# A change to a kernel

A Trainium2 kernel in raw Bass. Each change is traced through the code before it is run; then its result is given, and at the end why.

## The inputs

From the reference program:

~~~python
D_MODEL = 1024
BATCH = 1
SEQ = 256
DEPTH = 2
HEAD_DIM = 64
ATT_HEADS = D_MODEL // 128
ATT_WIDTH = ATT_HEADS * HEAD_DIM
DILATED_CONFIGS = ((128, 1), (512, 4), (2048, 16))
BLOCK = 128
ROPE_THETA = 10000.0
RWKV_HEAD = 64
RWKV_HEADS = D_MODEL // 128
RWKV_WIDTH = RWKV_HEADS * RWKV_HEAD
DECAY_LORA = 64
AAA_LORA = 64
GATE_LORA = 128
RWKV_COLS = 3 * RWKV_WIDTH + DECAY_LORA + AAA_LORA + GATE_LORA
GMLP_CHUNK = 128
GMLP_GROUPS = 8
GMLP_WIDTH = D_MODEL // 2
GMLP_GROUP_DIM = GMLP_WIDTH // GMLP_GROUPS
N_BRANCH = 3
IN_COLS = 3 * ATT_WIDTH + RWKV_COLS + 2 * GMLP_WIDTH + N_BRANCH * D_MODEL
D_FF = 2816
CONV_WIDTH = 3
RMS_EPS = 1e-6
LN_EPS = 1e-5
GN_EPS = 64e-5
N_HEADS = 8
KV_HEADS = 2
GROUP = N_HEADS // KV_HEADS
Q_DIM = N_HEADS * HEAD_DIM
KV_DIM = KV_HEADS * HEAD_DIM
WINDOW = 128
NUM_BUCKETS = 32
MAX_DISTANCE = 128
CONV_DIM = 512
CONV_WIDTH_2 = 31
N_BRANCHES = 2
GATE_DIM = N_BRANCHES * D_MODEL
PLE_DIM = 256
NEG_INF = -1e9
def setup_inputs(seed=0):
    out = dict(first_inputs(seed))
    for name, value in second_inputs(seed + 1).items():
        if name != "x":
            out[name + "_2"] = value
    return out
def setup_inputs(seed=0):
    import zlib
    import numpy as np
    out = dict(_drawn_inputs(seed))
    spreads = {}
    factors = {'norm_mix': 3.244,
     'rwkv_w_up': 8.0,
     'rwkv_a0': 8.0,
     'rwkv_k_k': 6.893,
     'rwkv_k_a': 5.451,
     'rwkv_gn_w': 8.0,
     'rwkv_gn_b': 8.0,
     'gmlp_ln_g': 8.0,
     'gmlp_ln_b': 8.0,
     'gmlp_b_s': 6.561,
     'ffn_conv_b': 8.0,
     'rel_bias_2': 8.0,
     'norm_ffn1_2': 5.476,
     'norm_mix_2': 6.201,
     'q_norm_2': 8.0,
     'k_norm_2': 8.0,
     'sink_2': 8.0,
     'conv_b_2': 12.279,
     'conv_ln_g_2': 20.535,
     'conv_ln_b_2': 20.197,
     'norm_ffn2_2': 6.141,
     'norm_pe_2': 64.0}
    for name, (base, spread) in spreads.items():
        noise = np.random.default_rng([zlib.crc32(name.encode()), seed]).standard_normal(out[name].shape)
        drawn = base * np.exp(spread * noise) if base else spread * noise
        out[name] = __import__('jax').numpy.asarray(drawn.astype(out[name].dtype))
    for name, factor in factors.items():
        out[name] = (out[name] * factor).astype(out[name].dtype)
    return out
~~~

## The kernel

This version passes the check below. Parts that the changes do not touch are left out, as marked.

~~~python
import math
from contextlib import ExitStack
import numpy as np
import concourse.bass as bass
from concourse import mybir
from concourse.alu_op_type import AluOpType as ALU
ACT = mybir.ActivationFunctionType
AX = mybir.AxisListType
F32 = mybir.dt.float32
F32R = mybir.dt.float32r
MUL, ADD, SUB, MAX, MIN = ALU.mult, ALU.add, ALU.subtract, ALU.max, ALU.min
S = 256
D = 1024
KD = 8
FF = 2816
KF = 22
L = 2
BT = 8
FIRST = 16
# ... lines 20 to 27 stand in the diff
CB = BT * 128
RAW, HL, RAWA = 7, 5, 2
U0 = 16512
KB = 1024
I_RWKV = 1536
# ... lines 33 to 37 left out
PAR2 = [("norm_ffn1_2", 8), ("norm_mix_2", 8), ("q_norm_2", 1), ("k_norm_2", 1), ("conv_w_2", 124),
# ... lines 39 to 41 left out
def par_columns():
    at, n = {}, 0
# ... lines 44 to 48 left out
        at[name, 0] = (n, w)
# ... lines 50 to 55 left out
CSTC = {}
# ... lines 57 to 91 left out
    return np.ascontiguousarray(np.concatenate([c[n] for n, _ in CST], axis=1).astype(np.float32))
# ... lines 93 to 106 left out
    return oh, np.ascontiguousarray(np.repeat(valid, 8, axis=0)), flip
class Signal:
    def __init__(self, handle, step=1):
        self.handle, self.step, self.n, self.at = handle, step, 0, {}
# ... lines 111 to 113 left out
    def then_inc(self, sig, *names, frees=None):
        sig.n += sig.step
        for name in names:
            sig.at[name] = sig.n
        if frees is not None:
            self.banks.freed[frees] = (sig, names[0])
        if self.instruction is not None:
            self.instruction.then_inc(sig.handle, sig.step)
# ... lines 122 to 126 left out
        self.last, self.turn = [None] * len(self.aps), {}
    def take(self, pool, use):
        n = self.turn[pool] = (self.turn.get(pool, -1) + 1) % len(pool)
        before, self.last[pool[n]] = self.last[pool[n]], use
        self.of[use] = pool[n]
        return before
# ... lines 133 to 137 left out
    def wait_ge(self, sig, name=None):
        if name is None:
            v = sig.n
        else:
            assert self.e is None or name in sig.at, name
            v = sig.at.get(name, 0)
        if v > self.seen.get(id(sig), 0):
            self.seen[id(sig)] = v
            if self.e is not None:
                self.e.wait_ge(sig.handle, v)
# ... lines 148 to 151 left out
    def mm(self, out, l, r, start, stop):
        return self.done(lambda e: e.matmul(out, l, r, start=start, stop=stop, skip_group_check=True))
# ... lines 154 to 156 left out
    def tt(self, out, a, b, op):
        return self.done(lambda e: e.tensor_tensor(out, a, b, op))
# ... lines 159 to 183 left out
    def act(self, out, in_, f, bias=None, scale=1.0, acc=None):
        kw = {}
        if bias is not None:
            kw["bias"] = bias
        if acc is not None:
            kw["accum_out"] = acc
        return self.done(lambda e: e.activation(out, in_, f, scale=scale, **kw))
class Flow:
# ... lines 192 to 197 left out
    def tick(self):
        for name in reversed(list(self.sides)):
            if next(self.sides[name], "end") == "end":
                del self.sides[name]
    def tiles(self, n):
        for _ in range(n):
            self.n += 1
            if self.n % BT == 0:
                self.at_block(self.n // BT - 1)
                self.tick()
    def chain(self, name, steps, step, first=False):
        g = self.steps(steps, step)
        if first:
            self.sides = {name: g, **self.sides}
        else:
            self.sides[name] = g
# ... lines 214 to 224 left out
    def finish(self, name):
# ... lines 226 to 248 left out
def rwkv_steps(l):
# ... lines 250 to 253 left out
    for c in range(2):
# ... lines 255 to 259 left out
        s += [("u1", c), "next", ("u12", c), "next", ("u2", c), "next", ("y", c), "next"]
    return s + [("centre",), "next", ("var",), "next", ("out",), ("ys1",)]
def att1_steps(l):
    return [("scores", 0), "next", ("scores", 1), ("flag", ("qk free", l)), ("max", 0), "next", ("exp", 0), ("max", 1), "next",
            ("divide", 0), ("exp", 1), "next", ("divide", 1), "next", "next", ("turn", 0), "next", ("until", ("ys free", l)), ("out", 0),
            ("turn", 1), "next", ("out", 1)]
def att2_steps(l):
    s = ["next", "next"]
    for p in range(2):
        s += [("scores", p), "next", ("max", p)] + [("out", 0)] * p
        s += ["next", ("exp", p), "next", ("divide", p), "next", "next", ("turn", p), "next"]
    return s + [("out", 1)]
# ... lines 272 to 287 stand in the diff
def main_order():
    s = []
    for l in range(L):
# ... lines 291 to 300 left out
        s += [("qk", l, p) for p in range(4)] + [("v", l), ("attention1", l)]
        s += [("branch2", l, p) for p in range(4)] + [("flag", ("ys free", l)), ("until", ("qk free", l))]
        s += [("gate", l, 1, p) for p in range(4)] + [("finish", ("att1", l))]
        s += [("branch0", l, m) for m in range(8)] + [("finish", ("rwkv", l)), ("pause if", (l, 2))]
        s += [("branch1", l, p) for p in range(4)] + [("pause", False), ("need", l, 2), ("out half", l), ("pause if", (l, 4))]
        s += [("wout", l, p) for p in range(4)] + [("need", l, 3), ("need", l, 4), ("norm2", l), ("slow", True)]
# ... lines 307 to 315 stand in the diff
        s += [("ple", l, m) for m in range(8)]
    return s
ORDER = main_order()
MAIN, WIDE, GEN, ONE, STAT = (0, 1, 3), (0, 1, 4, 5, 6, 7), (4, 5, 6, 7), (2,), (3,)
CONV, ATT2 = (4,), (5, 6, 7, 2)
# ... lines 321 to 323 left out
def build(nc, T):
    ctx = ExitStack()
    order = []
    with ctx:
        cur = [U0]
        def place(name, cols, dt=F32, at=None, parts=128):
            if at is None:
                at = cur[0]
# ... lines 332 to 351 left out
        def un(a, n):
            return ar[:, a * 256:(a + n) * 256]
        def alias(name, a, n, dt=F32R):
            return place(name, n * 256, dt, at=base + a * KB)
        def t256(ap, k):
            return ap[k] if isinstance(ap, list) else ap[:, k * 256:(k + 1) * 256]
        def t512(ap, k):
            return ap[:, k * 512:(k + 1) * 512]
        def halves(ap, n):
            return [t256(ap, 2 * k) for k in range(n)], [t256(ap, 2 * k + 1) for k in range(n)]
        def C(name):
            a, w = CSTC[name]
            return cst[:, a:a + w]
        def P(name, l=0, j=0, n=1):
            a, w = PARC[name, l]
            return par[:, a + j:a + j + n]
# ... lines 368 to 378 left out
        ps = Banks([b[:, :] for b in bank])
        statb, adab = bank[3][:, :], bank[2][:, :]
        signals = []
        def signal(name, step=1):
            signals.append(Signal(ctx.enter_context(nc.semaphore(name)), step))
            return signals[-1]
        pe_main, v_main, a_main, g_main = (signal(f"{e}_main") for e in ("pe", "dve", "act", "pool"))
        pe_rw, v_rw, a_rw, g_rw = (signal(f"{e}_rwkv") for e in ("pe", "dve", "act", "pool"))
        pe_at, v_at, a_at, g_at = (signal(f"{e}_attention") for e in ("pe", "dve", "act", "pool"))
        pe_cv, v_cv, a_cv = (signal(f"{e}_conv") for e in ("pe", "dve", "act"))
# ... lines 389 to 395 left out
        d_crow, d_par0, d_par, d_cst0, d_cst1, d_cst, d_lora, d_small, d_b2, d_scr, d_p, d_pp, d_pq, d_out = (
# ... lines 397 to 455 left out
        qk, sw = un(0, 8), un(8, 4)
# ... lines 457 to 469 left out
        oneh, relb, vmask, fb = un(97, 2), un(99, 1), un(100, 2), un(102, 2)
        flip = un(61, 1)[:, 0:128]
        ftmp2 = [un(97 + 2 * i, 2) for i in range(4)]
        gated = [un(89, 2), un(91, 2)]
        qr, sq = un(0, 5), un(6, 5)
        Vt2 = un(5, 1)
        Cb = ar[:, 11 * 256:11 * 256 + 4 * 286].rearrange("p (m t) -> p m t", m=4)
        gA, gC = un(73, 8), un(89, 8)
        rcol = sml[:, 176:178]
        S_ = un(28, 8).rearrange("p (s T k) -> p s T k", s=4, T=2)
        S8 = S_.rearrange("p s T k -> p (s T) k")
# ... lines 481 to 487 stand in the diff
        def v4(ap):
            return ap.rearrange("p (m T) -> p m T", m=4)
# ... lines 490 to 493 left out
        def tensor_program(e):
            pe = Line(e, ps)
            def take(pool, use):
                before = ps.take(pool, use)
                if before in ps.freed:
                    pe.wait_ge(*ps.freed[before])
                return ps(use)
            f = Flow(nothing, nothing)
            def tile(keys):
                b, i = divmod(f.n, BT)
                n = len(keys)
                assert i + n <= BT
                if e is None:
                    order.extend(keys)
                pe.wait_ge(v_main, ("lo", b))
                f.n += n
                cols = slice(i * 128, (i + n) * 128)
                return hi[b % HL][:, cols], lo[b % RAW][:, cols], [("block", b)] if i + n == BT else []
# ... lines 512 to 518 left out
            def start():
                pairs = Z_PAIRS[0]
                outs = [take(Z_START, ("z", 0, p)) for p in pairs]
                for k in range(KD):
                    for n, p in enumerate(pairs):
                        for j in range(2):
                            w, ends = plain_tile(("w_in", 0, k, ("c", I_RWKV + (2 * p + j) * 128)))
# ... lines 526 to 534 left out
            def proj(out, name, l, m, x, nk=KD, end=()):
                xh, xl, ready = x
                for k in range(nk):
                    wh, wl, ends = tile([(name, l, k, m)])
# ... lines 539 to 547 left out
            def pair(pool, use, name, l, cols, x, nk=KD):
# ... lines 549 to 551 left out
            def first_pairs(pool, uses, name, l, cols, x):
                xh, xl, ready = x
                outs = [take(pool, use) for use in uses]
                for k in range(KD):
                    for o, use, ms in zip(outs, uses, cols):
                        for j, m in enumerate(ms):
                            wh, wl, ends = tile([(name, l, k, m)])
# ... lines 559 to 568 left out
            def wide(name, l, x, outs, turns, nk=KD, ready=None):
                banks = {}
                for k, n in turns:
# ... lines 572 to 574 left out
                    wh, wl, ends = tile([(name, l, k, ("c", m))])
# ... lines 576 to 586 left out
            def token_rows(pools, uses, name, l, col, x, width):
                xh, xl, ready = x
                outs = [take(pool, use)[:, 0:width * 128] for pool, use in zip(pools, uses)]
                for k in range(KD):
                    wh, wl, ends = tile([(name, l, k, ("c", col + 128 * i)) for i in range(width)])
# ... lines 592 to 848 left out
            def attention2(l):
                def step(what, p):
                    if what == "scores":
                        for j in range(2):
                            o = [take(ATT2, ("s", l, p, g, j)) for g in range(2)]
                            pe.wait_ge(v_main, ("k norm", l))
                            for c in range(2):
                                for g in range(2):
                                    rows = slice(64 * g, 64 * g + 64)
                                    at = (2 * p + j) * 256 + c * 128
                                    i = pe.mm(t256(o[g], c), qr[rows, at:at + 128], qr[rows, 1024:1280], True, True)
                                    if c:
                                        i.then_inc(pe_at, ("s", l, p, g, j))
                    elif what == "turn":
                        for s in range(4):
                            o = take(ATT2, ("turn2", l, p, s))
                            pe.wait_ge(a_at, ("p2", l, p))
                            for a in range(2):
                                for c in range(2):
                                    i = pe.tp(o[:, a * 256 + c * 128:a * 256 + c * 128 + 128],
                                              S_[:, s, c, a * 128:(a + 1) * 128], C("ident"))
                            i.then_inc(pe_at, ("turn2", l, p, s))
                    elif what == "out":
                        o = take(ATT2, ("att2", l, p))
                        pe.wait_ge(a_at, ("turn2", l, p, 3))
                        pe.wait_ge(a_main, ("v2", l, 1))
                        for j in range(2):
                            for a in range(2):
                                for g in range(2):
                                    i = pe.mm(o[64 * g:64 * g + 64, j * 256:(j + 1) * 256],
                                              Vt2[:, a * 128 + 64 * g:a * 128 + 64 * g + 64], PT2[:, 2 * g + j, a, :],
                                              a == 0, a == 1)
# ... lines 881 to 899 stand in the diff
                    elif what == "var":
                        o = take(CONV, ("cvar", l))
                        pe.wait_ge(v_cv, ("csq total", l))
                        pe.mm(o[:, 0:256], C("ones"), t256(cy2, 0), True, True).then_inc(pe_cv, ("cvar", l))
# ... lines 904 to 906 left out
            def updates(kind, name, l, p, cols, x, ready, nk, together=False):
# ... lines 908 to 910 left out
                for k, j in turns:
# ... lines 912 to 914 left out
                    wh, wl, ends = tile([(name, l, k, cols[j])])
# ... lines 916 to 932 left out
            for item in ORDER:
# ... lines 934 to 995 left out
                elif what == "spatial":
                    l = q[0]
                    for c in range(2):
# ... lines 999 to 1002 left out
                        for m in range(4):
                            om = o[:, m * 128:(m + 1) * 128]
# ... lines 1005 to 1068 left out
                elif what == "f down":
                    i, l, p = q
                    updates(f"f down {i}", f"w_ffn{i}_out_2", l, p, [2 * p, 2 * p + 1], actw,
# ... lines 1072 to 1077 stand in the diff
                    if m == 0:
                        squares(("mx", l), ["sum", 6, 7])
                elif what == "rcol":
                    take(ONE, item)
                    pe.wait_ge(a_main, ("rs", ("mx", q[0])))
                    for c in range(2):
                        i = pe.mm(adab[:, c:c + 1], rs_t[0:1, c * 128:(c + 1) * 128], C("one")[0:1, 0:1], True, True)
                    i.then_inc(pe_main, item)
                elif what == "qkv":
                    l, p = q
                    pair(MAIN, item, "w_in_2", l, [("q", 2 * p), ("q", 2 * p + 1)] if p < 2 else [("c", 512)], h_in(("mx", l)))
                elif what == "v2":
                    token_rows((MAIN, MAIN), [(what, q[0], c) for c in range(2)], "w_in_2", q[0], 640, h_in(("mx", q[0])), 1)
                elif what == "qk norm":
                    l = q[0]
                    for p in range(3):
                        o = take(ATT2, (what, l, p))
                        pe.wait_ge(a_main, ("qk sq", l))
                        n = slice(p * 512, min(p * 512 + 512, 1280))
                        pe.mm(o[:, 0:n.stop - n.start], C("bom"), sq[:, n], True, True).then_inc(pe_main, (what, l, p))
                elif what == "attention2":
                    f.chain(("att2", q[0]), att2_steps(q[0]), attention2(q[0]))
# ... lines 1100 to 1113 left out
mw,
# ... lines 1115 to 1124 left out
        def vector_program(e):
# ... lines 1126 to 1130 left out
            def modulation(l, m, src):
                v.wait_ge(a_main, "c row")
                v.wait_ge(d_par0, "par0")
                at = l * 48 + m
# ... lines 1135 to 1184 left out
            def x_update(kind, l, m, o, use):
                norm, g, h, hl_ = next_norm(kind, l)
                x = t256(xT, m)
                for n, part in enumerate(o):
                    if n:
                        v.wait_ge(v_main, ("x part", norm, m))
                    last = n == len(o) - 1
# ... lines 1192 to 1422 left out
            def attention2(l):
                def step(what, p):
                    sk = P("sink_2", l, 4 * p, 4).unsqueeze(2).broadcast_to([128, 4, 2])
                    if what == "scores":
                        for j in range(2):
                            for g in range(2):
                                use = ("s", l, p, g, j)
                                v.wait_ge(pe_at, use)
                                v.wait_ge(a_main, ("bias2", 7))
                                v.stt(S_[:, 2 * g + j, :, :], ps(use).rearrange("p (T k) -> p T k", T=2), 0.125,
                                      bias2[:, 4 * g + 2 * p + j, :, :], MUL, ADD).then_inc(v_at, use, frees=use)
                    elif what == "max":
                        v.wait_ge(v_at, ("s", l, p, 1, 1))
                        v.reduce(mx2.rearrange("p (s T) -> p s T", s=4), S_, MAX).then_inc(v_at)
                        v.wait_ge(v_at)
                        v.tt(v4(mx2), v4(mx2), sk, MAX).then_inc(v_at)
                        v.wait_ge(v_at)
                        v.ts(nm2, mx2, -1.0, None, MUL).then_inc(v_at, ("max2", l, p))
                        v.wait_ge(v_at)
                        v.tt(v4(es2), v4(nm2), sk, ADD).then_inc(v_at, ("sink", l, p))
                    elif what == "divide":
                        v.wait_ge(a_at, ("exp2", l, p))
                        v.tt(rs2, rs2, es2, ADD).then_inc(v_at)
                        v.wait_ge(v_at)
                        v.recip(rs2, rs2).then_inc(v_at, ("divide2", l, p))
                    elif what == "out":
                        use = ("att2", l, p)
                        sl = slice(p * 512, (p + 1) * 512)
                        v.wait_ge(a_at, use)
                        v.tt(ysl[:, sl], ps(use), ysh[:, sl].bitcast(F32), SUB).then_inc(v_at, use, frees=use)
                return step
            def conv2(l):
                def w(m, j):
                    return P("conv_w_2", l, j * 4 + m)
                def step(what, *q):
                    if what == "taps":
                        pr, j0 = q
                        for j in range(j0, min(j0 + 2, CV)):
                            for m in (pr, pr + 1):
                                o = t256(cacc, m)
                                if j == 0:
                                    v.wait_ge(v_main, ("c", l, m))
                                    x = v.ts(o, Cb[:, m, 0:256], w(m, 0), P("conv_b_2", l, m), MUL, ADD)
                                else:
                                    v.wait_ge(v_cv, ("tap", l, m, j - 1))
                                    x = v.stt(o, Cb[:, m, j:j + 256], w(m, j), o, MUL, ADD)
                                x.then_inc(v_cv, ("tap", l, m, j))
# ... lines 1470 to 1476 stand in the diff
                            v.wait_ge(v_cv, ("conv sum", l, 2))
                            v.tt(cy2[:, 0:512], cacc[:, 0:512], cacc[:, 512:1024], ADD).then_inc(v_cv, ("conv half", l))
                            v.wait_ge(v_cv, ("conv half", l))
                            v.tt(cy2[:, 0:256], cy2[:, 0:256], cy2[:, 256:512], ADD).then_inc(v_cv, ("conv total", l))
                    elif what == "mean":
                        v.wait_ge(pe_cv, ("cmean", l))
                        v.stt(q4(cyc), bc(ps(("cmean", l))[:, 0:256], 1, [128, 4, 256]), -2.0, q4(cacc), MUL, ADD).then_inc(
                            v_cv, ("cmean", l), frees=("cmean", l))
                    elif what == "square":
                        v.wait_ge(a_cv, ("csq", l))
                        v.tt(cy2[:, 0:512], cy2[:, 0:512], cy2[:, 512:1024], ADD).then_inc(v_cv, ("csq half", l))
                        v.wait_ge(v_cv, ("csq half", l))
                        v.tt(cy2[:, 0:256], cy2[:, 0:256], cy2[:, 256:512], ADD).then_inc(v_cv, ("csq total", l))
                    elif what == "norm":
                        v.wait_ge(a_cv, ("crs", l))
                        v.tt(q4(cyc), q4(cyc), bc(cacc[:, 0:256], 1, [128, 4, 256]), MUL).then_inc(v_cv, ("cnorm", l))
                    elif what == "split":
                        for half in range(2):
                            sl = slice(half * 512, (half + 1) * 512)
                            v.wait_ge(a_cv, ("split", l, half))
                            v.tt(ycl[:, sl], cy2[:, sl], ych[:, sl].bitcast(F32), SUB).then_inc(v_cv, ("split", l, half))
                return step
            def rope(l, p):
# ... lines 1500 to 1502 left out
                v.tt(two(o), two(o), bc(C("cos"), 1, [128, 2, 256]), MUL).then_inc(v_main, ("cos", l, p))
                v.wait_ge(v_main, ("cos", l, p))
                v.wait_ge(g_main, ("sin", l, p))
                v.tt(o, o, s, ADD).then_inc(v_main, ("qk", l, p))
            def p_low(l):
                v.wait_ge(a_main, ("p", l))
                v.tt(pfl[:, :], pf, pfh[:, :].bitcast(F32), SUB).then_inc(v_main, ("p", l))
            def merge(name, l, m, h, low):
                v.wait_ge(a_main, (name, l, m))
                v.tt(t256(low, m), t256(merged, m), t256(h, m).bitcast(F32), SUB).then_inc(
# ... lines 1513 to 1524 left out
            for item in ORDER:
# ... lines 1526 to 1706 left out
                elif what == "f":
# ... lines 1708 to 1728 left out
                    if nid == ("f1", 0) and 1 <= m <= 8:
                        x = t256(xT, m - 1)
                        v.stt(x, x, P("norm_final", 0, m - 1), rs_t, MUL, MUL).then_inc(v_main, ("final x", m - 1))
# ... lines 1732 to 1736 left out
                elif what == "c" or what == "c last":
# ... lines 1738 to 1747 left out
                    m = 3 if what == "c last" else q[1] - 1
                    if m >= 0:
                        th = gated[m % 2]
                        v.wait_ge(a_main, ("c th", l, m))
                        v.wait_ge(g_main, ("Cb", l))
# ... lines 1753 to 1758 stand in the diff
                    f.tiles(8 * n)
                    o = qr[:, p * 512:p * 512 + n * 256].rearrange("p (j t) -> p j t", j=n)
# ... lines 1761 to 1764 left out
                elif what == "v2":
                    f.tiles(8)
                elif what == "qk norm":
                    l = q[0]
                    v.wait_ge(a_main, ("qk rs", l))
                    v.stt(qr[:, 0:1024], qr[:, 0:1024], P("q_norm_2", l), sq[:, 0:1024], MUL, MUL).then_inc(v_main)
                    v.stt(qr[:, 1024:1280], qr[:, 1024:1280], P("k_norm_2", l), sq[:, 1024:1280], MUL, MUL).then_inc(
                        v_main, ("k norm", l))
                elif what == "attention2":
                    f.chain(("att2", q[0]), att2_steps(q[0]), attention2(q[0]))
# ... lines 1775 to 1780 left out
                elif what == "attn out":
# ... lines 1782 to 1785 left out
                    v.wait_ge(a_main, ("gate2", l, p))
                    v.stt(merged[:, sl], gA[:, sl], 1.0, ps(item), ADD, MUL).then_inc(v_main, item, frees=item)
                elif what == "conv out":
# ... lines 1789 to 1792 left out
                    v.wait_ge(a_main, ("gate2", l, 4 + p))
                    v.stt(gc, gc, 1.0, ps(item), ADD, MUL).then_inc(v_main, ("conv out gated", l, p), frees=item)
                    mg = merged[:, p * 512:(p + 1) * 512]
                    v.wait_ge(v_main, ("conv out gated", l, p))
# ... lines 1797 to 1820 left out
        def scalar_program(e):
# ... lines 1822 to 1829 left out
            def square(norm, m):
# ... lines 1831 to 1884 left out
            def rwkv(l):
                def step(what, *q):
# ... lines 1887 to 1894 left out
                    elif what == "lora":
# ... lines 1896 to 1898 left out
                        for j in range(2):
                            m = 2 * half + j
                            a.act(t256(ld, m), t256(ps(("decay", l, half)), j), ACT.Exp, bias=negw0[:, 4 * l + m:4 * l + m + 1],
                                  scale=-1.0).then_inc(a_rw, ("exp w", l, m), frees=("decay", l, half) if j else None)
                        a.wait_ge(pe_rw, ("rate", l, half))
                        for j in range(2):
                            m = 2 * half + j
                            a.act(t256(a_, m), t256(ps(("rate", l, half)), j), ACT.Tanh, bias=halfa0[:, 4 * l + m:4 * l + m + 1],
                                  scale=0.5).then_inc(a_rw, ("rate", l, half), frees=("rate", l, half) if j else None)
# ... lines 1908 to 1923 left out
                    elif what == "middle":
                        a.wait_ge(v_rw, ("scan", l, 7))
                        a.act(elm.unsqueeze(2), Lc.rearrange("p (m c t) -> p m c t", m=4, c=2)[:, :, 1, 63:64], ACT.Exp,
                              scale=-1.0).then_inc(a_rw, ("el", l))
# ... lines 1928 to 2018 left out
            def attention1(l):
                def step(what, p):
# ... lines 2021 to 2028 left out
                    elif what == "turn":
                        for s in range(3):
                            use = ("turn", l, p, s)
                            a.wait_ge(pe_at, use)
                            a.act(PT1[:, :, 128 * s:128 * (s + 1)], by_h(ps(use), 4), ACT.Copy).then_inc(a_at, use, frees=use)
                    elif what == "out":
# ... lines 2035 to 2037 left out
                        a.act(ysh[:, p * 512:(p + 1) * 512], ps(use), ACT.Copy).then_inc(a_at, use)
                return step
            def attention2(l):
                def step(what, p):
                    if what == "exp":
                        a.wait_ge(v_at, ("sink", l, p))
                        a.act(es2, es2, ACT.Exp).then_inc(a_at)
                        a.wait_ge(v_at, ("max2", l, p))
                        for j in range(8):
                            a.act(S_[:, j // 2, j % 2, :], S_[:, j // 2, j % 2, :], ACT.Exp, bias=nm2[:, j:j + 1],
                                  acc=rs2[:, j:j + 1]).then_inc(a_at, *([("exp2", l, p)] if j == 7 else []))
                    elif what == "divide":
                        a.wait_ge(v_at, ("divide2", l, p))
                        for j in range(8):
                            a.act(S_[:, j // 2, j % 2, :], S_[:, j // 2, j % 2, :], ACT.Identity, scale=rs2[:, j:j + 1]).then_inc(
                                a_at, *([("p2", l, p)] if j == 7 else []))
                    elif what == "turn":
                        for s in range(4):
                            use = ("turn2", l, p, s)
                            a.wait_ge(pe_at, use)
                            a.act(PT2[:, s, :, :].rearrange("p a t -> p (a t)"), ps(use), ACT.Copy).then_inc(a_at, use, frees=use)
                    elif what == "out":
                        use = ("att2", l, p)
                        a.wait_ge(pe_at, use)
# ... lines 2062 to 2079 stand in the diff
                    elif what == "var":
                        vr = cacc[:, 0:256]
                        a.wait_ge(pe_cv, ("cvar", l))
                        a.act(vr, ps(("cvar", l))[:, 0:256], ACT.Ln, bias=C("eps5"), scale=2.0).then_inc(
                            a_cv, ("cvar", l), frees=("cvar", l))
                        a.wait_ge(a_cv, ("cvar", l))
                        a.act(vr, vr, ACT.Exp, scale=-0.5).then_inc(a_cv, ("crs", l))
                    elif what == "silu":
                        a.wait_ge(v_cv, ("cnorm", l))
                        for half in range(2):
                            for m in (2 * half, 2 * half + 1):
                                a.act(t256(cy2, m), t256(cyc, m), ACT.Silu, bias=P("conv_ln_b_2", l, m),
                                      scale=P("conv_ln_g_2", l, m)).then_inc(a_cv, ("conv y", l, m))
                            sl = slice(half * 512, (half + 1) * 512)
# ... lines 2094 to 2100 stand in the diff
                i, l, m = item[1:]
                if m >= 4:
                    a.wait_ge(v_main, ("act", (f"f{i}", l), m - 4))
                for j in range(2):
                    use = (*item, j)
                    a.wait_ge(pe_main, use)
                    a.act(t256(ftmp2[m % 4], j), t256(ps(use), 1), ACT.Copy).then_inc(a_main, ("share", *use))
            def ffn_halves(nid, m, x, sig_name):
                a.wait_ge(v_main, sig_name)
                a.act(t256(acth, m), x, ACT.Copy).then_inc(a_main, ("act", nid, m))
            a.wait_ge(d_crow, "c row")
            a.act(crow[0:1, :], crow[0:1, :], ACT.Silu).then_inc(a_main, "c act")
            for half in range(2):
# ... lines 2114 to 2118 left out
                a.act(crow[:, half * 512:(half + 1) * 512], ps(use), ACT.Copy, scale=1024.0).then_inc(
# ... lines 2120 to 2123 left out
            for item in ORDER:
# ... lines 2125 to 2314 left out
                elif what == "c" or what == "c last":
# ... lines 2316 to 2320 left out
                    m = 3 if what == "c last" else q[1] - 1
                    if m >= 0:
                        th = gated[m % 2][:, 0:256]
                        a.wait_ge(v_main, ("c th", l, m))
# ... lines 2325 to 2330 stand in the diff
                elif what == "qkv":
                    l, p = q
                    f.tiles(16 if p < 2 else 8)
                    if p == 2:
                        a.wait_ge(v_main, item)
                        a.act(sq, qr, ACT.Square).then_inc(a_main, ("qk sq", l))
                        a.table()
                elif what == "v2":
                    l = q[0]
                    f.tiles(8)
                    a.wait_ge(a_main, ("rcol", l))
                    for c in range(2):
                        a.wait_ge(pe_main, (what, l, c))
                        a.act(Vt2[:, c * 128:(c + 1) * 128], ps((what, l, c))[:, 0:128], ACT.Identity,
                              scale=rcol[:, c:c + 1]).then_inc(a_main, (what, l, c), frees=(what, l, c))
                elif what == "qk norm":
                    l = q[0]
                    for p in range(3):
                        use = (what, l, p)
                        n = slice(p * 512, min(p * 512 + 512, 1280))
                        a.wait_ge(pe_main, use)
                        a.act(sq[:, n], ps(use)[:, 0:n.stop - n.start], ACT.Ln, bias=C("eps6")).then_inc(a_main, use, frees=use)
# ... lines 2353 to 2359 stand in the diff
                        f.tiles(16)
                    p = 7 if what == "gate2 last" else q[1] - 1
                    if p >= 0:
                        dst = (gA if p < 4 else gC)[:, (p % 4) * 512:(p % 4 + 1) * 512]
                        a.wait_ge(v_main, ("gate2", l, p))
                        a.act(dst, dst, ACT.Tanh).then_inc(a_main, ("gate2", l, p))
                elif what == "attn out":
                    f.tiles(8)
                elif what == "conv out":
                    l, p = q
                    f.tiles(8)
                    for m in (2 * p - 2, 2 * p - 1) if p else ():
                        a.wait_ge(v_main, ("conv out", l, m // 2))
                        merge("m2", l, m, mh)
                    for m in (6, 7) if p == 3 else ():
                        a.wait_ge(v_main, ("conv out", l, 3))
# ... lines 2376 to 2390 left out
        def pool_program(e):
# ... lines 2392 to 2395 left out
            for item in ORDER:
# ... lines 2397 to 2431 left out
                elif what == "qk":
# ... lines 2433 to 2436 left out
                    g.tt(two(s), two(s), bc(C("sin"), 1, [128, 2, 256]), MUL).then_inc(g_main, ("sin", l, p))
# ... lines 2438 to 2459 left out
                elif what == "mixer2":
                    l = q[0]
                    g.wait_ge(v_main, ("x", ("mx", l), 7))
                    g.memset(Cb, 0.0).then_inc(g_main, ("Cb", l))
                elif what == "c":
# ... lines 2465 to 2470 stand in the diff
                    f.chain(("att2", q[0]), att2_steps(q[0]), nothing)
                elif what == "ple":
                    f.tiles(8)
        def sync_program(e):
# ... lines 2475 to 2503 left out
            ident, cos = CSTC["ident"][0], CSTC["cos"][0]
            s.dma(crow[0:1, :], T["crow"]).then_inc(d_crow, "c row")
            s.dma(cst[:, 0:ident], T["cst"][:, 0:ident]).then_inc(d_cst0, "cst0")
# ... lines 2507 to 2514 left out
            for item in ORDER:
# ... lines 2516 to 2588 left out
                    f.tiles(2 * KF)
                elif what == "f":
# ... lines 2591 to 2596 stand in the diff
                    f.chain(("att2", q[0]), att2_steps(q[0]), nothing)
                elif what == "f first":
                    pass
# ... lines 2600 to 2633 left out
def packed_parameters(inputs):
    cols = []
    for l in range(L):
        for name, w in PAR1 + PAR2:
# ... lines 2638 to 2643 left out
            else:
                cols.append(v.reshape(w, 128).T)
    for name, w in PARG:
        cols.append(np.asarray(inputs[name], np.float32).reshape(w, 128).T)
    return np.ascontiguousarray(np.concatenate(cols, axis=1))
def stream(inputs, order, nblk):
    out = np.zeros((nblk, 128, BT, 128), np.float32)
    for n, (name, l, k, m) in enumerate(order):
        w = inputs[name[0]][l, name[1]] if isinstance(name, tuple) else inputs[name][l]
        rows = w[k * 128:(k + 1) * 128]
        if name == "w_attn_out_2":
# ... lines 2655 to 2660 stand in the diff
            t = np.concatenate([rows[:, 64 * m[1]:64 * m[1] + 64], rows[:, 64 * (m[1] + 4):64 * (m[1] + 4) + 64]], axis=1)
        out[n // BT, :, n % BT, :] = t
    return out.reshape(nblk, 128, BT * 128)
# ... lines 2664 to 2706 left out
~~~

## The check

Each version is built for the chip and then run in the instruction-level simulator with its race detector on. The run must end, and the outputs must be finite and agree with the reference within bounds. A version can fail by a data race, a semaphore race, a deadlock, NaN or inf, wrong values, a read of memory that it has not written, or a refusal by the build. The simulator fills memory that was never written with NaN and refuses most reads of bytes that still belong to an earlier tile.

## Change 1, to the kernel above

~~~diff
--- before.py
+++ after.py
@@ -20,8 +20,9 @@
 PLAIN = 8
 SUMMED = 5
 CW, CV = 31, 20
+TW = S + CW - CV - 1
 NT1 = 58 * 8 + 24 * 4 + 64 + 44 * 8 + 22 * 8
-NT2 = 2 * (44 * 8 + 22 * 8) + 30 * 8 + 32 + 32 + 64 + 64 + 16
+NT2 = 2 * (44 * 8 + 22 * 8) + 30 * 8 + 32 + 32 + 64 + 64 + 16 + 4 * 11
 NBLK = L * (NT1 + NT2) // BT
 NABLK = L * 48
 PAR0 = 78
@@ -272,16 +273,8 @@
 def conv2_steps(l):
     s = []
     for pair in (0, 2):
-        todo = [(m, j) for m in (pair, pair + 1) for j in range(CV, CW)]
-        built = []
         for j in range(0, CV, 2):
-            s += [("taps", pair, j)]
-            if j >= 4:
-                s += [("pe tap", pair, *t) for t in built.pop(0)]
-            built.append(todo[:3])
-            del todo[:3]
-            s += [("diag", pair, *t) for t in built[-1]] + ["next"]
-        assert not any(built), built
+            s += [("taps", pair, j), "next"]
         s += [("conv sum", pair)]
     return s + ["next", ("mean",), "next", ("square",), "next", ("var",), "next", ("norm",), ("silu",), "next", ("split",)]
 LN_STEPS = [("stats",), "next", ("sqrt",), "next", ("recip",), "next", ("norm",)]
@@ -307,9 +300,11 @@
         s += [("up first", l)] + [("up", l, m) for m in range(KF + 2)] + [("down", l, p) for p in range(4)]
     for l in range(L):
         s += [("f first", 1, l)] + [("f", 1, l, m) for m in range(KF + 2)] + [("f down", 1, l, p) for p in range(4)]
-        s += [("mixer2", l), ("c", l, 0), ("c", l, 1), ("c", l, 2), ("conv2", l), ("c", l, 3), ("c last", l), ("rcol", l)]
-        s += [("qkv", l, p) for p in range(3)] + [("v2", l), ("qk norm", l), ("attention2", l)]
-        s += [("gate2", l, p) for p in range(8)] + [("gate2 last", l), ("finish", ("att2", l))]
+        s += [("mixer2", l), ("c", l, 0), ("c", l, 1), ("c", l, 2), ("conv2", l), ("tap halves", l, (0, 1)), ("c", l, 3),
+              ("c last", l), ("rcol", l), ("taps", l, 0)]
+        s += [("qkv", l, p) for p in range(3)] + [("tap halves", l, (2, 3)), ("v2", l), ("qk norm", l), ("attention2", l)]
+        s += [("gate2", l, 0), ("gate2", l, 1), ("taps", l, 2)] + [("gate2", l, p) for p in range(2, 8)]
+        s += [("gate2 last", l), ("finish", ("att2", l))]
         s += [("attn out", l, p) for p in range(4)] + [("finish", ("conv2", l))]
         s += [("conv out", l, p) for p in range(4)] + [("wo", l, p) for p in range(4)]
         s += [("f first", 2, l)] + [("f", 2, l, m) for m in range(KF + 2)] + [("f down", 2, l, p) for p in range(4)]
@@ -481,7 +476,7 @@
         PT2 = un(36, 8).rearrange("p (s a t) -> p s a t", s=4, a=2)
         mx2, nm2, rs2, es2 = sml[:, 144:152], sml[:, 152:160], sml[:, 160:168], sml[:, 168:176]
         cacc, cyc, cy2 = un(16, 4), un(20, 4), un(24, 4)
-        diag = [un(61, 4)[:, i * 128:(i + 1) * 128] for i in range(8)]
+        Ch, Cl = ([alias(name, at, 4)[:, i * TW:(i + 1) * TW] for i in range(3)] for name, at in (("Ch", 20), ("Cl", 24)))
         pf, pfh, pfl = un(49, 2), alias("pfh", 51, 2), alias("pfl", 57, 2)
         pp, ppq = [un(73, 8), un(97, 8)], un(81, 8)
         ptmp = [un(99, 1), un(100, 1)]
@@ -881,19 +876,8 @@
                         i.then_inc(pe_at, ("att2", l, p))
                 return step
             def conv2(l):
-                taps = [0]
                 def step(what, *q):
-                    if what == "pe tap":
-                        pr, m, j = q
-                        if (m, j) == (pr, CV):
-                            take(CONV, ("conv", l, pr))
-                        d = diag[taps[0] % 8]
-                        taps[0] += 1
-                        pe.wait_ge(a_cv, ("diag", l, m, j))
-                        pe.wait_ge(v_main, ("c", l, m))
-                        pe.mm(t256(ps(("conv", l, pr)), m - pr), d, Cb[:, m, j:j + 256], j == CV, j == CW - 1).then_inc(
-                            pe_cv, ("tap", l, m, j))
-                    elif what == "mean":
+                    if what == "mean":
                         o = take(CONV, ("cmean", l))
                         pe.wait_ge(v_cv, ("conv total", l))
                         pe.mm(o[:, 0:256], C("ones"), t256(cy2, 0), True, True).then_inc(pe_cv, ("cmean", l))
@@ -1072,6 +1056,23 @@
                             lambda k: pe.wait_ge(v_main, ("act", (f"f{i}", l), k)), KF)
                 elif what == "conv2":
                     f.chain(item, conv2_steps(q[0]), conv2(q[0]))
+                elif what == "taps":
+                    l, pr = q
+                    o = take(CONV, ("conv", l, pr))
+                    for m in (pr, pr + 1):
+                        pe.wait_ge(v_cv, ("tap halves", l, m))
+                        for j in range(CV, CW):
+                            wh, wl, ends = tile([("conv_w_2", l, j, ("diag", m))])
+                            om = t256(o, m - pr)
+                            ch, cl = (x[m % 3][:, j - CV:j - CV + 256] for x in (Ch, Cl))
+                            pe.mm(om, wl, ch, j == CV, False)
+                            pe.mm(om, wh, ch, False, False)
+                            i = pe.mm(om, wh, cl, False, j == CW - 1)
+                            names = ends + ([("conv", l, pr)] if (m, j) == (pr + 1, CW - 1) else [])
+                            if names:
+                                i.then_inc(pe_main, *names)
+                            if ends:
+                                f.tick()
                 elif what == "c":
                     l, m = q
                     pair((MAIN[0:2], (5,), MAIN, MAIN)[m], item, "w_in_2", l, [("c", 1280 + m * 128), ("c", 768 + m * 128)], h_in(("mx", l)))
@@ -1470,7 +1471,7 @@
                     elif what == "conv sum":
                         pr = q[0]
                         o = cacc[:, pr * 256:(pr + 2) * 256]
-                        v.wait_ge(pe_cv, ("tap", l, pr + 1, CW - 1))
+                        v.wait_ge(pe_main, ("conv", l, pr))
                         v.wait_ge(v_cv, ("tap", l, pr + 1, CV - 1))
                         v.tt(o, o, ps(("conv", l, pr)), ADD).then_inc(v_cv, ("conv sum", l, pr), frees=("conv", l, pr))
                         if pr == 2:
@@ -1753,6 +1754,13 @@
                         v.stt(Cb[:, m, 15:271], th[:, 0:256], 1.0, th[:, 256:512], ADD, MUL).then_inc(v_main, ("c", l, m))
                 elif what == "conv2":
                     f.chain(item, conv2_steps(q[0]), conv2(q[0]))
+                elif what == "tap halves":
+                    l = q[0]
+                    for m in q[1]:
+                        v.wait_ge(a_cv, ("tap high", l, m))
+                        v.tt(Cl[m % 3], Cb[:, m, CV:CV + TW], Ch[m % 3].bitcast(F32), SUB).then_inc(v_cv, ("tap halves", l, m))
+                elif what == "taps":
+                    f.tiles(2 * (CW - CV))
                 elif what == "qkv":
                     l, p = q
                     n = 2 if p < 2 else 1
@@ -2062,18 +2070,8 @@
                         a.act(ysh[:, p * 512:(p + 1) * 512], ps(use), ACT.Copy).then_inc(a_at, use)
                 return step
             def conv2(l):
-                built = [0]
                 def step(what, *q):
-                    if what == "diag":
-                        pr, m, j = q
-                        n = built[0]
-                        built[0] += 1
-                        if n >= 8:
-                            a.wait_ge(pe_cv, ("tap", l, *conv_taps[n - 8]))
-                        a.wait_ge(d_cst1, "cst1")
-                        a.act(diag[n % 8], C("ident"), ACT.Identity, scale=P("conv_w_2", l, j * 4 + m)).then_inc(
-                            a_cv, ("diag", l, m, j))
-                    elif what == "square":
+                    if what == "square":
                         a.wait_ge(v_cv, ("cmean", l))
                         a.act(cy2, cyc, ACT.Square).then_inc(a_cv, ("csq", l))
                         a.table()
@@ -2094,7 +2092,6 @@
                             a.wait_ge(a_cv, ("conv y", l, 2 * half + 1))
                             a.act(ych[:, sl], cy2[:, sl], ACT.Copy).then_inc(a_cv, ("split", l, half))
                 return step
-            conv_taps = [(m, j) for pr in (0, 2) for m in (pr, pr + 1) for j in range(CV, CW)]
             def merge(name, l, m, h):
                 a.act(t256(h, m), t256(merged, m), ACT.Copy).then_inc(a_main, (name, l, m))
             def ffn_shares(item):
@@ -2325,6 +2322,15 @@
                         a.act(th, th, ACT.Tanh).then_inc(a_main, ("c th", l, m))
                 elif what == "conv2":
                     f.chain(item, conv2_steps(q[0]), conv2(q[0]))
+                elif what == "tap halves":
+                    l = q[0]
+                    for m in q[1]:
+                        a.wait_ge(v_main, ("c", l, m))
+                        if m == 3:
+                            a.wait_ge(pe_main, ("conv", l, 0))
+                        a.act(Ch[m % 3], Cb[:, m, CV:CV + TW], ACT.Copy).then_inc(a_cv, ("tap high", l, m))
+                elif what == "taps":
+                    f.tiles(2 * (CW - CV))
                 elif what == "rcol":
                     a.wait_ge(pe_main, item)
                     a.act(rcol, adab[:, 0:2], ACT.Copy).then_inc(a_main, item, frees=item)
@@ -2353,7 +2359,7 @@
                     a.wait_ge(a_main, (what, l, 2))
                     a.act(sq, sq, ACT.Exp, scale=-0.5).then_inc(a_main, ("qk rs", l))
                 elif what == "attention2":
-                    f.chain(("att2", q[0]), att2_steps(q[0]), attention2(q[0]), True)
+                    f.chain(("att2", q[0]), att2_steps(q[0]), attention2(q[0]))
                 elif what == "gate2" or what == "gate2 last":
                     l = q[0]
                     if what == "gate2":
@@ -2465,6 +2471,8 @@
                     f.tiles(16)
                 elif what == "conv2":
                     f.chain(item, conv2_steps(q[0]), nothing)
+                elif what == "taps":
+                    f.tiles(2 * (CW - CV))
                 elif what == "qkv":
                     f.tiles(16 if q[1] < 2 else 8)
                 elif what == "attention2":
@@ -2591,6 +2599,8 @@
                     f.tiles(16 if 2 <= q[2] < KF else 0)
                 elif what == "conv2":
                     f.chain(item, conv2_steps(q[0]), nothing)
+                elif what == "taps":
+                    f.tiles(2 * (CW - CV))
                 elif what == "qkv":
                     f.tiles(16 if q[1] < 2 else 8)
                 elif what == "attention2":
@@ -2655,6 +2665,8 @@
             rows = np.concatenate([w[64 * k:64 * k + 64], w[64 * (k + 4):64 * (k + 4) + 64]])
         if isinstance(m, int):
             t = rows[:, m * 128:(m + 1) * 128]
+        elif m[0] == "diag":
+            t = np.diag(w[k, m[1] * 128:(m[1] + 1) * 128])
         elif m[0] == "c":
             t = rows[:, m[1]:m[1] + 128]
         else:
~~~

### Trace

1. Hunks in order.
   - Constants: `TW = 256+31-20-1 = 266`; `NT2` grows by 44.
   - `conv2_steps` loses "diag" and "pe tap".
   - `ORDER` gains "tap halves" and "taps".
   - `diag` (units 61-64) is replaced by `Ch` (units 20-23, shared with `cyc`) and `Cl` (units 24-27, shared with `cy2`), three slots each.
   - TensorE gets item "taps": bank 4 (`CONV`), weights from the stream, and `pe_main` names `("conv", l, pr)`.
   - VectorE: "conv sum" now waits on `pe_main`; new "tap halves" signals on `v_cv`.
   - ScalarE: diag code goes, "tap high" signals on `a_cv`, and `attention2` loses `first=True`.
   - Pool and sync: `f.tiles(22)`.
   - Host stream: a "diag" tile.

2. Shapes. Slot i covers columns 266i to 266i+265, so the last ends at 798 of 1024. The source `Cb[:, m, 20:286]` ends exactly at the end of the 286-column row. Tap j=20 reads slot columns 0:256, j=25 reads 5:261, j=30 reads 10:266. These equal `Cb[:, m, j:j+256]`, and no index leaves its slot.

3. Tile count. Each "taps" takes 2*11 = 22 tiles, 44 per layer. NT1 = 1152 and NT2 = 1504+44 = 1548, so `NBLK = 2*2700/8 = 675`, exact. TensorE, VectorE, ScalarE, pool and sync all count 22 per item. Does a layer now starting mid-block break `assert i + n <= BT`? The printed second-half keys (`v2` has width 1, and each tap is one key) are single, so i+1 <= 8. Offsets in layer 0 are 6 after the first taps and (6+40+8+32+22) mod 8 = 4 after the second; layer 1 returns to 0. Mid-block item ends already occur with `f down` (44 tiles each). The rest of `pair` and `updates` is left out.

4. Accumulation in bank 4. For m=pr, j=20, the first product has start True and the other 32 have False. For m=pr+1 the start clears bits over the whole bank, as the Trainium skill's PSUM page says, but not data. The m=pr half is already complete, so it keeps its sum. Side matmuls at a tick inside the group go to other banks; "cmean" and "cvar", also bank 4, come later in the chain.

5. Operands. `wl`, `wh`, `Ch` and `Cl` form the three products of a split multiply, as elsewhere. ScalarE writes `Ch` as F32R, and VectorE writes `Cb - Ch` into F32R `Cl`, reading `Ch` through a float32 bitcast, as for `ysl` and `ycl`. All are SBUF operands at 4-byte multiples.

6. Who writes before each read? On VectorE, item ("c",l,2) yields m=1, so m=0 and 1 exist before "tap halves" (0,1). "c last" yields m=3, before (2,3). ScalarE waits `("c", l, m)`, VectorE waits `("tap high", l, m)`, and TensorE waits `("tap halves", l, m)`. The first read of every slot follows its writer.

7. Slot reuse: m=0,1,2,3 use slots 0,1,2,0. For m=3 ScalarE waits `pe_main ("conv", l, 0)`, attached to the last product of m=1, after all reads of slot 0. Matmuls complete in program order per the TensorE page. VectorE writes `Cl[0]` only after the "tap high" that follows that wait. VectorE's old read of `Ch[0]` precedes the "tap halves" that TensorE had waited on. Closed.

8. Could `cyc` or `cy2` be written while TensorE still reads `Ch` or `Cl`? "conv sum" for pr=2 waits `("conv", l, 2)` before the first `cy2` write; `cyc` follows in "mean", after "cmean". ScalarE touches them only after `v_cv ("cmean", l)`. Closed.
   Do the slots, written earlier than `cyc` used to be, hit live data? `Cb` depends on pool's memset, which waits on the "x" update of tile 7, after `f down 1`. So the feed-forward readers are done. `qr`, `Vt2`, `sq`, `Cb`, `cacc`, `S_` and `PT2` fill 0-19 and 28-43, not 20-27. Some aliases are left out, but the old `cyc` write already overlapped the gate2 stretch, so h of `mx` is unlikely there.

9. Deadlock by ticks, layer 0, counting tiles after the conv2 item: c3 to 16, taps to 38, qkv to 78, v2 to 86, gate2 0 to 102, gate2 1 to 118, taps 2 to 140. "conv sum" 0 runs at tick 11 (tile 88), long after taps 0. TensorE takes bank 4 again at tile 118 and waits for it, already behind VectorE's point. "conv sum" 2 runs at tick 21 (tile 168), after tile 140. Layer 1, shifted by 4 tiles, moves each by at most one tick.
   ScalarE's m=3 wait needs TensorE's taps 0, which needs halves 0 and 1, issued by VectorE before. No cycle.

10. Chain order on ScalarE. `tick` walks the chains reversed, so with `first=True` attention ran after conv2. Without it attention runs first, as on TensorE and VectorE. Within a tick all three now share one order, so no cross wait arises. Banks of the chains are distinct (4 against 5, 6, 7, 2).

11. Removed waits. ScalarE's `d_cst1` wait went with its read of `ident`. TensorE's `("c", l, m)` wait went with its read of `Cb`. `diag` has no other printed user.

12. Does calling `alias("Ch", 20, 4)` three times under one name matter? All three give the same address, shape and dtype; whether `place` rejects a repeated name is in left-out lines.

13. Values. The stream takes `np.diag(w[k, m*128:...])` with k=j. The parameter index `j*4+m` over 128-wide columns matches a [31,512] layout. Any rescaling in `packed_parameters` is left out. `rows` for k above 0 is an empty slice and goes unused.

14. Weighing. The riskiest new access is ScalarE's overwrite of slot 0 for m=3, closed by `a.wait_ge(pe_main, ("conv", l, 0))`. Unseen parts (the name check in `place`, a scale on the weights, mid-block ends) leave some doubt, but no printed line fails. The forecast is a pass.

Verdict before the run: it passes the check (chance of passing: 77 in 100).

### Result

The version passed the check.

## Why change 1 passed

A near version deadlocked:

~~~text
DeadlockException: Deadlock detected!
simulate(): machine quiescent with 61 timeline(s) still parked — deadlock:
  core 0 I-10439: parked on SemWait { wait: SyncWait { sync_type: semaphore, id: 101, ant_name: Some("dve_main"), wait_mode: sem_ge_imm, wait_value: Some(1091), wait_reg: None }, receive_overhead_ns: 29 }
  core 0 I-10
~~~

From that version to this one:

~~~diff
--- before.py
+++ after.py
@@ -2360,5 +2360,5 @@
                     a.act(sq, sq, ACT.Exp, scale=-0.5).then_inc(a_main, ("qk rs", l))
                 elif what == "attention2":
-                    f.chain(("att2", q[0]), att2_steps(q[0]), attention2(q[0]), True)
+                    f.chain(("att2", q[0]), att2_steps(q[0]), attention2(q[0]))
                 elif what == "gate2" or what == "gate2 last":
                     l = q[0]
~~~

The place that could most easily break is the order of the two chains on ScalarE. `tick` walks `reversed(list(self.sides))`, so the plain `f.chain(("att2", q[0]), att2_steps(q[0]), attention2(q[0]))` runs attention before conv2, as VectorE does.

Layer 0, counted from the conv2 item: 16+22+40+8 = 86 tiles pass before attention2 starts, so its first tick is 11, and `("out", 1)`, its fifteenth, falls on tick 25. Conv2's `("norm",), ("silu",)` also falls on tick 25. There VectorE's "out" waits `a_at` for `("att2", l, 1)`, then issues "norm". ScalarE's "silu" waits `v_cv ("cnorm", l)`.

With the near version's `True`, ScalarE issues "silu" first. It waits for "norm", which stands behind VectorE's "out", which waits for ScalarE's "out", which stands behind "silu". That closes a cycle. The message shows a wait for `dve_main` at 1091, likely a consumer of the halted VectorE; it does not name the pair.

The kernel before the change also had `True`. Without the 22 tap tiles attention started after 64 tiles, so its last "out" fell on tick 23, two before "silu". The rule, in-order issue with each wait's producer reachable, comes from the code; the message shows only the deadlock.

On a chip. No chip run of this version is shown, and a pass in the simulator leaves that open.

The trace in hindsight. The forecast was right. Step 10 decided it by finding the shared chain order, but it never ran the meeting at tick 25. Its "so no cross wait arises" is false: at that tick ScalarE waits on VectorE for "cnorm", and VectorE on ScalarE for "att2"; the shared order makes these waits harmless. Step 2's "the last ends at 798" is off: by its own slot formula the last column is 797. Step 9's tile and tick counts hold, but it followed only the taps, not attention's chain. Steps 3, 8, 12 and 13 rested partly on left-out lines, step 8 on a guess about the old `cyc` write. The pass settles, for the simulator, the repeated `alias` name, the mid-block ends and the weight scale.

To carry over. When a change adds stream tiles between the starts of two tick-driven chains, recompute which steps now share a tick, and compare each engine's order of the chains there against the waits that cross between engines.
